# A change to a kernel

A Trainium2 kernel in raw Bass. Each change is traced through the code before it is run; then its result is given, and at the end why.

## The inputs

From the reference program:

~~~python
D_MODEL = 2048
BATCH = 1
SEQ = 256
DEPTH = 1
MEM_LEN = 256
NORM_EPS = 1e-6
DA_HEADS = 8
DA_QK_DIM = 64
DA_V_DIM = 2 * DA_QK_DIM
DA_WIDTH = DA_HEADS * DA_V_DIM
Q_BLOCK = 128
HG_HEADS = 8
HG_DK = 128
HG_DV = 128
HG_WIDTH = HG_HEADS * HG_DV
HG_CHUNK = 64
MIX_WIDTH = DA_WIDTH + HG_WIDTH
DA_Q_COLS = DA_HEADS * 2 * DA_QK_DIM
DA_K_COLS = DA_HEADS * 2 * DA_QK_DIM
DA_V_COLS = DA_WIDTH
HG_KEY_COLS = HG_HEADS * HG_DK
HG_VAL_COLS = HG_HEADS * HG_DV
IN_SIZES = (DA_Q_COLS, DA_K_COLS, DA_V_COLS, HG_KEY_COLS, HG_KEY_COLS, HG_VAL_COLS, HG_VAL_COLS)
IN_COLS = sum(IN_SIZES)
IN_SPLITS = tuple(int(v) for v in np.cumsum(IN_SIZES)[:-1])
REL_BUCKETS = 32
REL_MAX_DIST = 128
CX_HEADS = 4
CX_HEAD_DIM = 128
CX_WIDTH = CX_HEADS * CX_HEAD_DIM
FFN_HIDDEN = ((8 * D_MODEL // 3 + 255) // 256) * 256
N_MIXERS = 2
N_HEADS = 16
HEAD_DIM = 128
N_KV_GROUPS = 4
HEADS_PER_GROUP = N_HEADS // N_KV_GROUPS
CMP_BLOCK = 32
CMP_STRIDE = 16
CMP_HIDDEN = 2 * HEAD_DIM
def setup_inputs(seed=0):
    out = dict(first_inputs(seed))
    for name, value in second_inputs(seed + 1).items():
        if name != "x":
            out[name + "_2"] = value
    return out
def setup_inputs(seed=0):
    import zlib
    import numpy as np
    out = dict(_drawn_inputs(seed))
    spreads = {}
    factors = {'mix_post_g': 3.448,
     'cross_pre_g': 4.381,
     'cross_post_g': 4.263,
     'mem_norm_g': 2.83,
     'ffn_pre_g': 3.685,
     'ffn_post_g': 5.279,
     'da_subln_g': 4.14,
     'hg_onorm_g': 5.927,
     'rel_bias_2': 3.511,
     'mix_norm_g_2': 8.0,
     'ffn_norm_g_2': 6.915,
     'final_norm_g_2': 7.747,
     'cmp_pos_k_2': 8.0,
     'cmp_pos_v_2': 10.162}
    for name, (base, spread) in spreads.items():
        noise = np.random.default_rng([zlib.crc32(name.encode()), seed]).standard_normal(out[name].shape)
        drawn = base * np.exp(spread * noise) if base else spread * noise
        out[name] = __import__('jax').numpy.asarray(drawn.astype(out[name].dtype))
    for name, factor in factors.items():
        out[name] = (out[name] * factor).astype(out[name].dtype)
    return out
~~~

## The kernel

This version passes the check below. Parts that the changes do not touch are left out, as marked.

~~~python
from contextlib import ExitStack
import concourse.bass as bass
from concourse import mybir
F32 = mybir.dt.float32
F32R = mybir.dt.float32r
ALU = mybir.AluOpType
ACT = mybir.ActivationFunctionType
X = mybir.AxisListType.X
P = 128
D = 2048
T = 2
S = T * P
NB = 512
HB = 256
SLOTS = 4
UE = 1024
EPS = 1e-6
DA_H, DA_D = 8, 64
HG_H, HG_D = 8, 128
Q_DA, K_DA, V_DA, F_HG, Q_HG, I_HG, G_HG = (1024 * n for n in range(7))
# ... lines 21 to 26 left out
FH = 5632
PAIRS = FH // NB
# ... lines 29 to 33 left out
NC_, CSTR, CLEN, CHID = 15, 16, 32, 256
# ... lines 35 to 64 left out
def build(nc, a, out):
    ctx = ExitStack()
    with ctx:
        base = (nc.sbuf_base + 31) // 32 * 32
        place = {}
        def at(name, shape, offset, dt=F32):
            return nc.alloc_sbuf_tensor_at(name, shape, dt, offset=base + offset)
        o_raw, o_wh, o_wl = 0, 16384, 32768
        o_ah, o_al = 49152, 65536
        o_x, o_ga, o_gb, o_r = 81920, 98304, 106496, 114688
# ... lines 75 to 78 left out
        act_hi = at("act_hi", [P, 16, S], o_ah, F32R)
        act_lo = at("act_lo", [P, 16, S], o_al, F32R)
# ... lines 81 to 85 left out
        g_b = at("g_b", [P, D], o_gb)
        b_da = at("b_da", [P, DA_H, S], o_ga)
        ff_s = at("ff_s", [P, T, NB], o_ga)
        ff_h = at("ff_h", [P, T, NB], o_ga + 4096)
        ht_hi = at("ht_hi", [P, FKT, S], o_r, F32R)
# ... lines 91 to 97 stand in the diff
        o += 8192
        masks = at("masks", [P, 1024], o); o += 4096
        dec = at("dec", [P, LEVELS, S], o)
        junk_m1 = at("junk_m1", [P, D], o)
# ... lines 102 to 133 left out
        for n in range(2):
            if n == 1:
                post = at("post", [P, 2, CLEN], o); o += 256
# ... lines 137 to 162 left out
        ident = at("ident", [P, P], o); o += 512
# ... lines 164 to 166 left out
        sub_g = at("sub_g", [P, P], o); o += 512
# ... lines 168 to 173 left out
        ss8 = st[:, 96:104].rearrange("p (t c) -> p t c", t=T)
        ss_y = st[:, 104:106]
# ... lines 176 to 180 left out
        ss16 = st[:, 32:64]
# ... lines 182 to 185 left out
        def sem(name):
            return ctx.enter_context(nc.semaphore(name))
        raw_full = [sem(f"raw_full{n}") for n in range(SLOTS)]
        hi_done, lo_done, unit_used = sem("hi_done"), sem("lo_done"), sem("unit_used")
        pair_free = [sem("pair_free0"), sem("pair_free1")]
        consts_in, masks_in, mem_in = sem("consts_in"), sem("masks_in"), sem("mem_in")
        tables_in, ident_in = sem("tables_in"), sem("ident_in")
        x_in = [sem(f"x_in{n}") for n in range(4)]
        ga_in, gb_in, bias_in = sem("ga_in"), sem("gb_in"), sem("bias_in")
        gains_in, gains_turned, gains_ready = sem("gains_in"), sem("gains_turned"), sem("gains_ready")
        chain_a, chain_d, chain_p = sem("act_step"), sem("dve_step"), sem("pool_step")
        tab_ready, bt_ready, bt_sb, bc_sb, bt_stored = (
# ... lines 198 to 210 stand in the diff
            "out2": spec(a["nsa_w_out_2"], 8, 4),
            "ff2": spec(a["ffn_w_in_2"], 8, 22), "fo2": spec(a["ffn_w_out_2"], 22, 4),
        }
        at_unit, at_pair = 0, [0, 0]
        for name, s in gemms.items():
            s["u0"], s["pair0"] = at_unit, list(at_pair)
# ... lines 217 to 225 stand in the diff
            assert at_unit % SLOTS == 0
        def bodies(eng, s, body, step=2):
            n = s["chunks"]
# ... lines 229 to 234 left out
        def sp_unit(sp, cyc, j, src, n=UE, shape=2):
            sp.wait_ge(lo_done, (cyc + j // SLOTS) * SLOTS + j % SLOTS + 1)
            sp.dma_start(raw[:, j % SLOTS, 0:n].rearrange("p (k n) -> p k n", k=shape), src)\
              .then_inc(raw_full[j % SLOTS], 16)
        def act_unit(act, cyc, j, n=UE):
            act.wait_ge(raw_full[j % SLOTS], (cyc + j // SLOTS) * 16 + 16)
            act.wait_ge(unit_used, (cyc + j // SLOTS) * SLOTS + j % SLOTS + 1)
            nc.scalar.activation(wh[:, j % SLOTS, 0:n], raw[:, j % SLOTS, 0:n], ACT.Copy).then_inc(hi_done, 1)
        def dve_unit(dve, cyc, j, n=UE):
            dve.wait_ge(hi_done, (cyc + j // SLOTS) * SLOTS + j % SLOTS + 1)
            nc.vector.tensor_tensor(wl[:, j % SLOTS, 0:n], raw[:, j % SLOTS, 0:n],
                                    wh[:, j % SLOTS, 0:n].bitcast(F32), ALU.subtract).then_inc(lo_done, 1)
        def pe_unit(pe, cyc, j, pair, hi, lo, k0, first, last):
            pe.wait_ge(lo_done, SLOTS + (cyc + j // SLOTS) * SLOTS + j % SLOTS + 1)
            for k in range(2):
                whk = wh[:, j % SLOTS, k * NB:(k + 1) * NB]
                wlk = wl[:, j % SLOTS, k * NB:(k + 1) * NB]
                for t in range(T):
                    dst = g[:, 2 * pair + t, :]
                    h = hi[:, k0 + k, t * P:(t + 1) * P]
                    l = lo[:, k0 + k, t * P:(t + 1) * P]
                    nc.tensor.matmul(dst, h, whk, start=(first and k == 0), stop=False)
                    nc.tensor.matmul(dst, h, wlk, start=False, stop=False)
                    ins = nc.tensor.matmul(dst, l, whk, start=False, stop=(last and k == 1))
            ins.then_inc(unit_used, 1)
        def used(s, chunk):
            return SLOTS + s["u0"] + s["units"] * (chunk + 1)
        def cyc_of(s, i):
            return s["u0"] // SLOTS + i * (2 * s["units"] // SLOTS)
        def sp_gemm(sp, name, col=lambda c: c * NB):
# ... lines 265 to 270 left out
        def act_gemm(act, name, evac, turn=None, held=None, hold=False, also={}, done=0):
# ... lines 272 to 297 left out
        def act_copy_out(act, name, dst, norm=None):
            s = gemms[name]
            def evac(i, c):
                chunk = 2 * i + c
                act.wait_ge(unit_used, used(s, chunk))
                if norm is None:
                    nc.scalar.activation(dst(chunk), g[:, 2 * (c % 2):2 * (c % 2) + 2, :], ACT.Copy)\
                      .then_inc(pair_free[c % 2], 1)
                    return
                act.wait_ge(rstd_done, NORM[norm] + 1)
                for t in range(T):
                    ins = nc.scalar.activation(dst(chunk)[:, t, :], g[:, 2 * (c % 2) + t, :], ACT.Copy,
                                               scale=rstd(norm)[:, t:t + 1])
                ins.then_inc(pair_free[c % 2], 1)
            return evac
        def act_squares_out(act, name, post, junk):
            s = gemms[name]
            def evac(i, c):
                chunk = 2 * i + c
                act.wait_ge(unit_used, used(s, chunk))
                for t in range(T):
                    nc.scalar.activation(junk[:, c % 2, t, :], g[:, 2 * (c % 2) + t, :], ACT.Square,
                                         accum_out=ss8[:, t, bass.ds(chunk, 1)]).then_inc(ss_done, 1)
            return evac
        def act_squares_x(act, name, junk):
            s = gemms[name]
            def evac(i, c):
                chunk = 2 * i + c
                act.wait_ge(pair_free[c % 2], s["pair0"][c % 2] + i + (2 if c >= 0 else 1))
                for t in range(T):
                    nc.scalar.activation(junk[:, c % 2, t, :], x[:, t, bass.ds(chunk * NB, NB)], ACT.Square,
                                         accum_out=ss8[:, t, bass.ds(chunk, 1)]).then_inc(ss_done, 1)
            return evac
        def dve_gemm(dve, name, evac=None, turn=None, also={}, done=0):
# ... lines 332 to 352 left out
        def dve_scale_out(dve, name, post, y, gains):
            s = gemms[name]
            def evac(i, c, last=False):
                chunk = 2 * i + c
                dve.wait_ge(ss_done, SS[post] + T * chunk + T)
                if last:
                    link_d(dve, nc.vector.tensor_reduce(ss_y, ss8, X, ALU.add))
                    nc.vector.tensor_scalar(ss_y, ss_y, 1.0 / D, EPS, ALU.mult, ALU.add).then_inc(var_done, 1)
                dve.wait_ge(gb_in, 16 * gains)
                nc.vector.tensor_tensor(y[:, bass.ds(2 * chunk, 2), :, :],
                                        g[:, 2 * (c % 2):2 * (c % 2) + 2, :].rearrange("p t (b n) -> p b t n", b=2),
                                        g_b[:, bass.ds(chunk * NB, NB)].rearrange("p (b o n) -> p b o n", b=2, o=1)
                                        .broadcast_to([P, 2, T, HB]), ALU.mult).then_inc(pair_free[c % 2], 1)
                if last:
                    dve_rstd(dve, post)
# ... lines 368 to 373 stand in the diff
                chunk = 2 * i + c
                dve.wait_ge(unit_used, used(s, chunk))
                xc = x[:, :, bass.ds(chunk * NB, NB)]
                nc.vector.tensor_tensor(xc, g[:, 2 * (c % 2):2 * (c % 2) + 2, :], xc, ALU.add).then_inc(pair_free[c % 2], 1)
            return evac
        def pe_gemm(pe, name, hi=None, lo=None, turn=None, also={}):
            s = gemms[name]
            hi, lo = (act_hi, act_lo) if hi is None else (hi, lo)
            def body(i, chunks, first):
                for j in range(chunks * s["units"]):
                    c, u = j // s["units"], j % s["units"]
                    if u == 0:
                        pe.wait_ge(pair_free[c], s["pair0"][c] + i + 1)
# ... lines 387 to 393 left out
        NORM, SS = {}, {}
        at_ss = 0
        for n, parts in (("n1", 2), ("nmem", 2), ("post1", 8), ("ncx", 2), ("postcx", 8), ("nff", 2), ("postff", 8),
                         ("n2", 2), ("nff2", 2), ("nfin", 8)):
            NORM[n], SS[n] = len(NORM), at_ss
# ... lines 399 to 408 stand in the diff
            return st[:, 72 + 2 * NORM[name]:74 + 2 * NORM[name]]
        def act_squares(act, name, src, junk):
            for t in range(T):
                nc.scalar.activation(junk[t], src[:, t, :], ACT.Square, accum_out=ss[:, t:t + 1]).then_inc(ss_done, 1)
        def act_sqrt(act, name, sums=ss):
            act.wait_ge(var_done, NORM[name] + 1)
            nc.scalar.activation(rstd(name), sums, ACT.Sqrt).then_inc(sqrt_done, 1)
        def dve_var(dve, name):
            dve.wait_ge(ss_done, SS[name] + 2)
            nc.vector.tensor_scalar(ss, ss, 1.0 / D, EPS, ALU.mult, ALU.add).then_inc(var_done, 1)
        def dve_rstd(dve, name):
            dve.wait_ge(sqrt_done, NORM[name] + 1)
            nc.vector.reciprocal(rstd(name), rstd(name)).then_inc(rstd_done, 1)
            dve.wait_ge(rstd_done, NORM[name] + 1)
        def dve_add_block(dve, name, b):
            if name in ADDED:
                post, _, y = ADDED[name]
# ... lines 426 to 465 left out
        def pe_turn_bank(pe, name, b):
            n, src, ready = TURNS[name]
            bank = BANKS[name] + b
            ready(pe, b)
            if bank >= 4:
                pe.wait_ge(lo_evac, bank - 3)
            for k in range(2):
                for t in range(T):
                    ins = nc.tensor.transpose(m[:, bank % 4, (2 * k + t) * P:(2 * k + t + 1) * P], src(2 * b + k, t),
                                              ident[:, :])
            ins.then_inc(turned, 1)
        def act_turn_bank(act, name, b):
            bank = BANKS[name] + b
            act.wait_ge(turned, bank + 1)
            src = m[:, bank % 4, :].rearrange("p (k n) -> p k n", k=2)
            if name not in GAIN:
                nc.scalar.activation(act_hi[:, 2 * b:2 * b + 2, :], src, ACT.Copy).then_inc(hi_evac, 1)
                return
            act.wait_ge(gains_ready, 1)
            for k in range(2):
                gk = g_cols[:, 16 * GAIN[name] + 2 * b + k:16 * GAIN[name] + 2 * b + k + 1]
                ins = nc.scalar.activation(act_hi[:, 2 * b + k, :], src[:, k, :], ACT.Copy, scale=gk)
            ins.then_inc(hi_evac, 1)
        def dve_turn_bank(dve, name, b):
            bank = BANKS[name] + b
            dve.wait_ge(hi_evac, bank + 1)
            src = m[:, bank % 4, :].rearrange("p (k n) -> p k n", k=2)
            hi = act_hi[:, 2 * b:2 * b + 2, :].bitcast(F32)
            if name not in GAIN:
                nc.vector.tensor_tensor(act_lo[:, 2 * b:2 * b + 2, :], src, hi, ALU.subtract).then_inc(lo_evac, 1)
                return
            for k in range(2):
                gk = g_cols[:, 16 * GAIN[name] + 2 * b + k:16 * GAIN[name] + 2 * b + k + 1]
                ins = nc.vector.scalar_tensor_tensor(out=act_lo[:, 2 * b + k, :], in0=src[:, k, :], scalar=gk,
                                                     in1=hi[:, k, :], op0=ALU.mult, op1=ALU.subtract)
            ins.then_inc(lo_evac, 1)
        def x_rows(k, t):
            return x[:, t, k * P:(k + 1) * P]
        def after_add(name):
            return lambda pe, b: pe.wait_ge(x_done, ADDED[name][1] + 2 * b + 2)
        def after_out2(pe, b):
            c, s = b // 2, gemms["out2"]
            pe.wait_ge(pair_free[c % 2], s["pair0"][c % 2] + c // 2 + 2)
# ... lines 509 to 515 stand in the diff
            "n2": (8, x_rows, after_add("n2")),
            "mix2": (8, lambda k, t: p2[:, t, k * P:(k + 1) * P],
                     lambda pe, b: [pe.wait_ge(n_kept[l], N_H // 2 + 1) for l in LANES]),
            "nff2": (8, x_rows, after_out2),
        }
        count = {"a": 0, "d": 0}
        def turned_in(pe, name, n=8):
            pe.wait_ge(lo_evac, BANKS[name] + n)
        def link_d(dve, ins):
            count["d"] += 1
            ins.then_inc(chain_d, 1)
            dve.wait_ge(chain_d, count["d"])
# ... lines 528 to 620 left out
        hg_summed, hg_far, hg_out, hg_kept = sem("hg_summed"), sem("hg_far"), sem("hg_out"), sem("hg_kept")
# ... lines 622 to 764 left out
        def dve_hg(dve):
# ... lines 766 to 771 left out
            def head(s, h, i, c):
                def units(first, n):
# ... lines 774 to 805 left out
                for t in range(T):
# ... lines 807 to 813 left out
                    nc.vector.tensor_reduce(at3[:, t, :], mp[:, :].rearrange("p (l s) -> p s l", l=8), X, ALU.add)\
                      .then_inc(hg_summed, 1)
                units(9, 3)
# ... lines 817 to 823 stand in the diff
        da_max, da_exp, da_mixed, da_back = (lane_sems(n) for n in ("da_max", "da_exp", "da_mixed", "da_back"))
        da_at, da_out, da_kept = (lane_sems(n) for n in ("da_at", "da_out", "da_kept"))
        da_q, da_k, da_qk, da_sc, da_w = [q_s, q_s1], [k_s, k_s1], [bq, bq1], [sc_da, sc_da1], [at3, at31]
        lam_step = sem("lam_step")
        mix_sq, mix_var, mix_sqrt, mix_done = sem("mix_sq"), sem("mix_var"), sem("mix_sqrt"), sem("mix_done")
        def dve_lambda(dve):
# ... lines 830 to 833 left out
            nc.vector.tensor_scalar(sub_g[:, :], sub_g[:, :], 1.0 - LAM_INIT, None, ALU.mult).then_inc(lam_step, 1)
# ... lines 835 to 840 left out
        def pool_da(pool):
            pool.wait_ge(hg_kept, HG_H + 1)
            pool.wait_ge(pair_free[1], gemms["in1b"]["pair0"][1] + 4)
            with pool.Fori(0, DA_H // 2) as i:
                for l in LANES:
                    pool.wait_ge(da_turned[l], i + 1)
# ... lines 847 to 885 stand in the diff
                act.sem_inc(da_kept[l], 1)
# ... lines 887 to 907 stand in the diff
            steps = count["d"]
            n_steps = 5 * 2
            def link(i, k, ins):
                ins.then_inc(chain_d, 1)
                dve.wait_ge(chain_d, steps + i * n_steps + k + 1)
            with dve.Fori(0, DA_H // 2) as i:
                for l in LANES:
                    dve.wait_ge(da_scored[l], i + 1)
# ... lines 916 to 925 stand in the diff
                    nc.vector.tensor_reduce(nmx_l[l][:, 2:4], s1, X, ALU.max, negate=True).then_inc(da_max[l], 1)
                for l in LANES:
                    rc_, sc_ = rc_l[l], da_sc[l]
# ... lines 929 to 931 left out
                    nc.vector.tensor_scalar(sc_[:, P:S], sc_[:, P:S], rc_[:, 1:2], None, ALU.mult).then_inc(chain_d, 1)
                    link(i, 5 + 4 * l, nc.vector.tensor_scalar(sc_[:, 2 * S:3 * S], sc_[:, 2 * S:3 * S], rc_[:, 3:4], None,
                                                               ALU.mult))
                    nc.vector.scalar_tensor_tensor(out=sc_[:, 0:P], in0=sc_[:, 0:P], scalar=rc_[:, 0:1], in1=sc_[:, P:S],
                                                   op0=ALU.mult, op1=ALU.add).then_inc(da_mixed[l], 1)
# ... lines 937 to 969 stand in the diff
        cx_staged, cx_turned, cx_copied, cx_scored = sem("cx_staged"), sem("cx_turned"), sem("cx_copied"), sem("cx_scored")
        cx_max, cx_exp, cx_soft, cx_back = sem("cx_max"), sem("cx_exp"), sem("cx_soft"), sem("cx_back")
        cx_pt, cx_out, cx_kept = sem("cx_pt"), sem("cx_out"), sem("cx_kept")
        CX_SCALE = P ** -0.5
        def pool_cx(pool):
            pool.wait_ge(pair_free[0], gemms["cq"]["pair0"][0] + 2)
            pool.wait_ge(pair_free[1], gemms["ckv"]["pair0"][1] + 2)
            with pool.Fori(0, CX_H) as h:
                pool.wait_ge(cx_turned, h + 1)
                nc.gpsimd.tensor_copy(xq_s[:, :, :], qx[:, :, bass.ds(h * P, P)]).then_inc(cx_staged, 1)
                nc.gpsimd.tensor_copy(xk_s[:, :, :], p1[:, :, bass.ds(h * P + KV, P)]).then_inc(cx_staged, 1)
# ... lines 981 to 1006 left out
        def act_cx(act):
            act.sem_inc(cx_kept, 1)
            with act.Fori(0, CX_H) as h:
# ... lines 1010 to 1012 left out
                for t in range(T):
                    nc.scalar.activation(xp[:, t, :], m[:, 1, t * S:(t + 1) * S], ACT.Exp, bias=nmx[:, 2 + t:3 + t],
                                         scale=CX_SCALE, accum_out=sm[:, t:t + 1]).then_inc(cx_exp, 1)
# ... lines 1016 to 1047 left out
        BLK_BANKS = ((1, 2), (3, 0))
# ... lines 1049 to 1203 left out
        def n_unit(fn, eng, gi, hj, streams, first, n=1, **kw):
# ... lines 1205 to 1207 left out
        def n_split(fn, eng, gi, hj, streams, first, n=1):
            if streams:
                for u in range(4 * hj + first + AHEAD, 4 * hj + first + AHEAD + n):
                    fn(eng, nr["u0"] // SLOTS + 2 * gi, u)
# ... lines 1212 to 1287 left out
        def act_n(act):
            for l in LANES:
                act.sem_inc(n_kept[l], 1)
            def group(gi, streams):
                for hj in range(HPG // 2):
# ... lines 1293 to 1301 left out
                    for l in LANES:
                        sc_ = n_sc[l]
                        act.wait_ge(n_max[l], i + 1)
                        for o1, w, n in SEG:
                            nc.scalar.activation(sc_[:, o1:o1 + w], sc_[:, o1:o1 + w], ACT.Exp, bias=nmx_l[l][:, n:n + 1],
                                                 accum_out=sm_l[l][:, n:n + 1]).then_inc(n_exp[l], 1)
# ... lines 1308 to 1314 left out
                    if hj == 1 and streams:
                        act.wait_ge(unit_used, used(nr, gi))
                        for t in range(T):
                            ins = nc.scalar.activation(p2[:, t, bass.ds(gi * NB + NB, NB)], g[:, t, :], ACT.Copy,
                                                       scale=rstd("n2")[:, t:t + 1])
# ... lines 1320 to 1326 left out
        def dve_n(dve):
# ... lines 1328 to 1330 left out
            def link(i, k, ins):
                ins.then_inc(chain_d, 1)
                dve.wait_ge(chain_d, steps + i * n_steps + k + 1)
            def group(gi, streams):
                for hj in range(HPG // 2):
                    i = gi * 2 + hj
                    n_split(dve_unit, dve, gi, hj, streams, 0)
                    for l in LANES:
# ... lines 1339 to 1341 left out
                        s0 = sc_[:, 0:S].rearrange("p (i n) -> p i n", i=2)
                        s1 = sc_[:, S:3 * S].rearrange("p (i n) -> p i n", i=2)
# ... lines 1344 to 1348 left out
                        link(i, 2 * l, nc.vector.tensor_tensor(s1, bk[2].rearrange("p (i n) -> p i n", i=2),
                                                               bias.broadcast_to([P, 2, S]), ALU.add))
                        mx = nmx_l[l][:, 0:6].rearrange("p (t b) -> p t b", b=3)
                        nc.vector.tensor_reduce(mx[:, :, 0], sc, X, ALU.max, negate=True)
# ... lines 1353 to 1359 stand in the diff
                        link(i, 4 + 2 * l, nc.vector.tensor_scalar(rc_[:, 0:6], sm_l[l][:, 0:6], 1e-30, None, ALU.max))
                        link(i, 5 + 2 * l, nc.vector.reciprocal(rc_[:, 0:6], rc_[:, 0:6]))
                        gv = gate[:, :, :].rearrange("p t (b h) -> p t b h", b=3)[:, :, :, bass.ds(2 * i + l, 1)]
                        nc.vector.tensor_tensor(rc_[:, 0:6].rearrange("p (t b) -> p t b", b=3),
                                                rc_[:, 0:6].rearrange("p (t b) -> p t b", b=3),
                                                gv.rearrange("p t b o -> p t (b o)"), ALU.mult).then_inc(n_gated[l], 1)
                        dve.wait_ge(n_gated[l], i + 1)
# ... lines 1367 to 1373 stand in the diff
            return bass.AP(tensor=ap1.tensor, offset=ap1.offset, ap=[[0, P], [1, n]])
        block = ctx.enter_context(nc.Block())
        @block.sync
        def _(sp):
# ... lines 1378 to 1381 left out
            sp.dma_start(ident[:, :], a["c_ident"]).then_inc(ident_in, 16)
            sp.dma_start(x[:, :, 0:NB], a["x"].rearrange("(t p) d -> p t d", p=P)[:, :, 0:NB]).then_inc(x_in[0], 16)
# ... lines 1384 to 1386 left out
                sp.dma_start(x[:, :, n * NB:(n + 1) * NB], a["x"].rearrange("(t p) d -> p t d", p=P)[:, :, n * NB:(n + 1) * NB])\
                  .then_inc(x_in[n], 16)
            sp_gemm(sp, "in1f", lambda c: c * NB + F_HG)
            sp_gemm(sp, "in1g", lambda c: c * NB + G_HG)
# ... lines 1391 to 1396 stand in the diff
            sp_gemm_cols(sp, "ff1")
            sp_gemm(sp, "fo1")
            sp_gemm(sp, "in2c", lambda c: c * NB + KC)
# ... lines 1400 to 1406 left out
            for t in range(T):
                sp.wait_ge(fin_done, t + 1)
# ... lines 1409 to 1411 left out
        def _(pool):
# ... lines 1413 to 1415 left out
            for n, k in enumerate(("lambda_q1", "lambda_k1", "lambda_q2", "lambda_k2")):
                pool.dma_start(lam4[:, n, :], bcast(a[k], DA_D)).then_inc(consts_in, 16)
# ... lines 1418 to 1421 left out
            rows = bt[:, :]
            skewed = bass.AP(tensor=rows.tensor, offset=rows.offset + P - 1, ap=[list(rows.ap[0]), [-1, P], [1, S]])
            pool.dma_start(dram_bias, skewed).then_inc(bt_stored, 16)
            pool_hg(pool)
            pool.wait_ge(bt_stored, 16)
            pool.wait_ge(lo_evac, BANKS["nmem"] + 8)
            pool.dma_start(b_da[:, :, :], dram_bias[0:DA_H].rearrange("h p k -> p h k")).then_inc(bias_in, 16)
            pool.dma_start(g_b[:, :], bcast(a["mix_post_g"], D)).then_inc(gb_in, 16)
            pool_da(pool)
            pool.wait_ge(pair_free[1], gemms["out1"]["pair0"][1] + 3)
            pool.dma_start(g_b[:, :], bcast(a["cross_post_g"], D)).then_inc(gb_in, 16)
            pool_cx(pool)
            pool.wait_ge(pair_free[1], gemms["co"]["pair0"][1] + 3)
            pool.dma_start(g_b[:, :], bcast(a["ffn_post_g"], D)).then_inc(gb_in, 16)
            pool.wait_ge(lo_evac, BANKS["n2"] + 8)
            for n, k in enumerate(("cmp_pos_k_2", "cmp_pos_v_2")):
                pool.dma_start(pos_s[:, n, :], a[k]).then_inc(cmp_in, 16)
            for n, k in enumerate(("cmp_w2_k_2", "cmp_w2_v_2")):
                pool.dma_start(w2[:, n, :, :], a[k].rearrange("(k p) d -> p k d", p=P)).then_inc(cmp_in, 16)
            pool.wait_ge(unit_used, SLOTS + cp["u0"] + 12)
            pool.dma_start(b_n[:, :, :], dram_bias[DA_H:DA_H + N_H].rearrange("h p k -> p h k")).then_inc(bias_in, 16)
            pool_n(pool)
            pool.wait_ge(lo_evac, BANKS["ff2"] + 2 * PAIRS)
            pool.dma_start(g_a[:, :], bcast(a["final_norm_g_2"], D)).then_inc(ga_in, 16)
        @block.tensor
        def _(pe):
# ... lines 1448 to 1459 left out
            nc.tensor.transpose(g[:, 2, 0:6 * 16], g_rows[:, :], ident[0:6 * 16, 0:6 * 16]).then_inc(gains_turned, 1)
            pe.wait_ge(gains_ready, 1)
            pe.wait_ge(bt_sb, 1)
            pe.wait_ge(bc_sb, 1)
            pe_gemm(pe, "in1f", turn="n1")
# ... lines 1465 to 1470 stand in the diff
            pe_cx(pe)
            pe_gemm(pe, "co", turn="cx")
            pe_ffn_in(pe, "ff1", "nff")
# ... lines 1474 to 1487 left out
        def _(act):
# ... lines 1489 to 1491 left out
            nc.scalar.activation(bt[:, :], g[0:24, 0, :], ACT.Copy).then_inc(bt_sb, 1)
# ... lines 1493 to 1499 left out
            act_gemm(act, "in1q", act_copy_out(act, "in1q", lambda c: p1[:, :, bass.ds(c * NB + Q_HG, NB)], "n1"),
                     held=lambda: g_out(1, -1), also=with_q)
            act_lambda(act)
# ... lines 1503 to 1511 stand in the diff
            act_cx(act)
            act_gemm(act, "co", act_squares_out(act, "co", "postcx", junk_r), "cx", done=SLOTS)
            act_sqrt(act, "postcx", ss_y)
# ... lines 1515 to 1531 left out
        def _(dve):
# ... lines 1533 to 1539 left out
            with_g, with_q = dve_gates(dve)
            dve_gemm(dve, "in1f", turn="n1")
            dve_gemm(dve, "in1g", also=with_g)
            dve_gemm(dve, "in1q", also=with_q)
# ... lines 1544 to 1552 stand in the diff
            dve_gemm(dve, "co", dve_scale_out(dve, "co", "postcx", y_r, 2), "cx", done=SLOTS)
            dve_ffn_in(dve, "ff1", "nff")
            dve_gemm(dve, "fo1", dve_scale_out(dve, "fo1", "postff", y_a, 3))
            dve_gemm(dve, "in2c", turn="n2")
# ... lines 1557 to 1598 left out
~~~

## The check

Each version is built for the chip and then run in the instruction-level simulator with its race detector on. The run must end, and the outputs must be finite and agree with the reference within bounds. A version can fail by a data race, a semaphore race, a deadlock, NaN or inf, wrong values, a read of memory that it has not written, or a refusal by the build. The simulator fills memory that was never written with NaN and refuses most reads of bytes that still belong to an earlier tile.

## Change 1, to the kernel above

~~~diff
--- before.py
+++ after.py
@@ -91,7 +91,7 @@
         ht_lo = at("ht_lo", [P, FKT, S], o_r + FKT * S * 4, F32R)
         junk_r = at("junk_r", [P, 2, T, NB], o_r)
         junk_x = at("junk_x", [P, T, D], o_r + 16384)
-        y_r = at("y_r", [P, 8, T, HB], o_r + 45056)
+        y_r = at("y_r", [P, 8, T, HB], o_r + 57344)
         p1 = at("p1", [P, T, IN1], o_r)
         o = o_r + 57344
         kk = at("kk", [P, T, 1024], o)
@@ -198,13 +198,14 @@
             sem("tab_ready"), sem("bt_ready"), sem("bt_sb"), sem("bc_sb"), sem("bt_stored"))
         ss_done, var_done, sqrt_done, rstd_done = sem("ss_done"), sem("var_done"), sem("sqrt_done"), sem("rstd_done")
         turned, hi_evac, lo_evac = sem("turned"), sem("hi_evac"), sem("lo_evac")
-        x_done, fin_done = sem("x_done"), sem("fin_done")
+        x_done, y_scaled, fin_done = sem("x_done"), sem("y_scaled"), sem("fin_done")
         out_done = sem("out_done")
         def spec(w, units, chunks):
             return {"w": w.rearrange("(k p) n -> p k n", p=P), "units": units, "chunks": chunks}
         gemms = {
             "in1f": spec(a["w_in"], 8, 2), "in1g": spec(a["w_in"], 8, 2), "in1q": spec(a["w_in"], 8, 4), "in1b": spec(a["w_in"], 8, 6),
-            "ckv": spec(a["w_ckv"], 8, 2), "out1": spec(a["w_out"], 8, 4), "cq": spec(a["w_cq"], 8, 1), "co": spec(a["w_co"], 2, 4),
+            "ckv": spec(a["w_ckv"], 8, 2), "out1h": spec(a["w_out"], 4, 4), "out1": spec(a["w_out"], 4, 4),
+            "cq": spec(a["w_cq"], 8, 1), "co": spec(a["w_co"], 2, 4),
             "ff1": spec(a["w_ffn_in"], 8, 22), "fo1": spec(a["w_ffn_out"], 22, 4),
             "in2c": spec(a["nsa_w_in_2"], 8, 2), "in2k": spec(a["nsa_w_in_2"], 8, 4), "cmp": {"units": 20, "chunks": 0},
             "in2q": spec(a["nsa_w_in_2"], 8, 1), "in2r": spec(a["nsa_w_in_2"], 8, 3),
@@ -217,9 +218,9 @@
             if name == "cmp":
                 at_unit += 20
                 at_pair = [at_pair[0] + 1, at_pair[1] + 1]
-            elif name == "in2r":
-                at_unit += 24
-                at_pair = [at_pair[0] + 3, at_pair[1]]
+            elif name in ("out1h", "in2r"):
+                at_unit += s["units"] * s["chunks"]
+                at_pair = [at_pair[0] + s["chunks"], at_pair[1]]
             else:
                 at_unit += s["units"] * s["chunks"]
                 at_pair = [at_pair[0] + (s["chunks"] + 1) // 2, at_pair[1] + s["chunks"] // 2]
@@ -368,6 +369,38 @@
                     dve.wait_ge(pair_free[0], s["pair0"][0] + s["chunks"] // 2 + 1)
                     dve.wait_ge(pair_free[1], s["pair0"][1] + s["chunks"] // 2 + 1)
             return evac
+        def half_of_mixer(chunk):
+            return p1[:, :, bass.ds(chunk * NB + Q_HG, NB)]
+        def act_squares_y(act, name, y, junk):
+            s = gemms[name]
+            def evac(i, c):
+                chunk = 2 * i + c
+                act.wait_ge(pair_free[c % 2], s["pair0"][c % 2] + i + (2 if c >= 0 else 1))
+                for t in range(T):
+                    nc.scalar.activation(junk[:, c % 2, t, :].rearrange("p (b n) -> p b n", b=2),
+                                         y[:, bass.ds(2 * chunk, 2), t, :], ACT.Square,
+                                         accum_out=ss8[:, t, bass.ds(chunk, 1)]).then_inc(ss_done, 1)
+            return evac
+        def dve_halves_out(dve, name, post, y, gains):
+            s = gemms[name]
+            def evac(i, c, last=False):
+                chunk = 2 * i + c
+                yc = y[:, bass.ds(2 * chunk, 2), :, :]
+                dve.wait_ge(unit_used, used(s, chunk))
+                nc.vector.tensor_tensor(yc, g[:, 2 * (c % 2):2 * (c % 2) + 2, :].rearrange("p t (b n) -> p b t n", b=2),
+                                        half_of_mixer(chunk).rearrange("p t (b n) -> p b t n", b=2), ALU.add)\
+                  .then_inc(pair_free[c % 2], 1)
+                dve.wait_ge(ss_done, SS[post] + T * chunk + T)
+                if last:
+                    link_d(dve, nc.vector.tensor_reduce(ss_y, ss8, X, ALU.add))
+                    nc.vector.tensor_scalar(ss_y, ss_y, 1.0 / D, EPS, ALU.mult, ALU.add).then_inc(var_done, 1)
+                dve.wait_ge(gb_in, 16 * gains)
+                nc.vector.tensor_tensor(yc, yc, g_b[:, bass.ds(chunk * NB, NB)].rearrange("p (b o n) -> p b o n", b=2, o=1)
+                                        .broadcast_to([P, 2, T, HB]), ALU.mult).then_inc(y_scaled, 1)
+                if last:
+                    dve_rstd(dve, post)
+                    dve.wait_ge(y_scaled, 4)
+            return evac
         def dve_add_out(dve, name):
             s = gemms[name]
             def evac(i, c, last=False):
@@ -399,10 +432,11 @@
             at_ss += parts
         BANKS = {}
         bank_at = 0
-        for n, banks in (("n1", 8), ("nmem", 8), ("mix1", 8), ("ncx", 8), ("cx", 2), ("nff", 8), ("ff1", 2 * PAIRS),
+        for n, banks in (("n1", 8), ("nmem", 8), ("mixh", 4), ("mix1", 4), ("ncx", 8), ("cx", 2), ("nff", 8), ("ff1", 2 * PAIRS),
                          ("n2", 8), ("mix2", 8), ("nff2", 8), ("ff2", 2 * PAIRS)):
             BANKS[n] = bank_at
             bank_at += banks
+        BANKS["mixh"] -= 4
         GAIN = {"n1": 0, "nmem": 1, "ncx": 2, "nff": 3, "n2": 4, "nff2": 5}
         ADDED = {"ncx": ("post1", 0, y_r), "nff": ("postcx", 16, y_r), "n2": ("postff", 32, y_a)}
         def rstd(name):
@@ -509,7 +543,8 @@
         TURNS = {
             "n1": (8, x_rows, lambda pe, b: pe.wait_ge(x_in[b // 2], 16)),
             "nmem": (8, lambda k, t: memx[:, t, k * P:(k + 1) * P], lambda pe, b: pe.wait_ge(mem_in, 16)),
-            "mix1": (8, lambda k, t: mixed_rows(k, t), lambda pe, b: pe.wait_ge(mix_done, 2 if b < 4 else 4)),
+            "mixh": (8, lambda k, t: mixed_rows(k, t), lambda pe, b: pe.wait_ge(mix_done, 2)),
+            "mix1": (4, lambda k, t: mixed_rows(k, t), lambda pe, b: pe.wait_ge(mix_done, 4)),
             "ncx": (8, x_rows, after_add("ncx")),
             "cx": (2, lambda k, t: qx[:, t, k * P:(k + 1) * P], lambda pe, b: pe.wait_ge(cx_kept, CX_H + 1)),
             "nff": (8, x_rows, after_add("nff")),
@@ -817,7 +852,7 @@
             hg_heads(dve, head, dve_turn_bank)
             count["d"] += HG_H
         LANES = range(2)
-        banks = [m, g]
+        banks = [[m[:, 0, :], m[:, 1, :], m[:, 2, :]], [m[:, 3, :], g[:, 2, :], g[:, 3, :]]]
         def lane_sems(name):
             return [sem(f"{name}{l}") for l in LANES]
         da_staged, da_turned, da_copied, da_scored = (lane_sems(n) for n in ("da_staged", "da_turned", "da_copied", "da_scored"))
@@ -847,39 +882,48 @@
                     for dst, col in ((da_q[l], Q_DA), (da_k[l], K_DA)):
                         nc.gpsimd.tensor_copy(dst[:, :, :], p1[:, :, bass.ds((2 * i + l) * P + col, P)])\
                           .then_inc(da_staged[l], 1)
+        oh = gemms["out1h"]
+        def sp_half(sp):
+            with sp.Fori(0, DA_H // 2) as i:
+                for u in range(4):
+                    sp_unit(sp, oh["u0"] // SLOTS + i, u, oh["w"][:, 8 + 2 * u:10 + 2 * u, bass.ds(i * NB, NB)])
         def pe_da(pe):
             pe.wait_ge(hg_kept, HG_H + 1)
             for l in LANES:
                 pe.sem_inc(da_turned[l], 1)
             with pe.Fori(0, DA_H // 2) as i:
+                pe.wait_ge(pair_free[0], oh["pair0"][0] + i + 1)
                 for l in LANES:
                     pe.wait_ge(da_staged[l], 2 * i + 2)
                     pe.wait_ge(da_kept[l], i + 1)
                     for n, src in enumerate((da_q[l], da_k[l])):
                         for t in range(T):
-                            ins = nc.tensor.transpose(banks[l][:, 0, (2 * n + t) * P:(2 * n + t + 1) * P], src[:, t, :],
+                            ins = nc.tensor.transpose(banks[l][0][:, (2 * n + t) * P:(2 * n + t + 1) * P], src[:, t, :],
                                                       ident[:, :])
                     ins.then_inc(da_turned[l], 1)
+                pe_unit(pe, oh["u0"] // SLOTS + i, 0, 0, act_hi, act_lo, 8, True, False)
                 for l in LANES:
                     pe.wait_ge(da_copied[l], i + 1)
                     for q0, keys in ((0, P), (P, S)):
                         for j in range(2):
                             r = slice(j * DA_D, (j + 1) * DA_D)
-                            ins = nc.tensor.matmul(banks[l][:, 1 + j, q0:q0 + keys], da_qk[l][r, q0:q0 + P],
+                            ins = nc.tensor.matmul(banks[l][1 + j][:, q0:q0 + keys], da_qk[l][r, q0:q0 + P],
                                                    da_qk[l][r, S:S + keys], start=(q0 == 0), stop=(q0 != 0),
                                                    skip_group_check=True)
                     ins.then_inc(da_scored[l], 1)
+                for u in range(1, 4):
+                    pe_unit(pe, oh["u0"] // SLOTS + i, u, 0, act_hi, act_lo, 8 + 2 * u, False, u == 3)
                 for l in LANES:
                     pe.wait_ge(da_mixed[l], 2 * i + 2)
                     for n, o1 in enumerate((0, S, S + P)):
-                        ins = nc.tensor.transpose(banks[l][:, 3, n * P:(n + 1) * P], da_sc[l][:, o1:o1 + P], ident[:, :])
+                        ins = nc.tensor.transpose(banks[l][0][:, n * P:(n + 1) * P], da_sc[l][:, o1:o1 + P], ident[:, :])
                     ins.then_inc(da_back[l], 1)
                 for l in LANES:
                     pe.wait_ge(da_at[l], i + 1)
                     v = [p1[:, t, bass.ds((2 * i + l) * P + V_DA, P)] for t in range(T)]
-                    nc.tensor.matmul(banks[l][:, 0, 0:P], da_w[l][:, 0, :], v[0], start=True, stop=True)
-                    nc.tensor.matmul(banks[l][:, 0, P:S], da_w[l][:, 1, :], v[0], start=True, stop=False)
-                    nc.tensor.matmul(banks[l][:, 0, P:S], da_w[l][:, 2, :], v[1], start=False, stop=True)\
+                    nc.tensor.matmul(banks[l][1][:, 0:P], da_w[l][:, 0, :], v[0], start=True, stop=True)
+                    nc.tensor.matmul(banks[l][1][:, P:S], da_w[l][:, 1, :], v[0], start=True, stop=False)
+                    nc.tensor.matmul(banks[l][1][:, P:S], da_w[l][:, 2, :], v[1], start=False, stop=True)\
                       .then_inc(da_out[l], 1)
         def act_da(act):
             for l in LANES:
@@ -887,21 +931,26 @@
             with act.Fori(0, DA_H // 2) as i:
                 for l in LANES:
                     act.wait_ge(da_turned[l], i + 2)
-                    nc.scalar.activation(da_qk[l][:, :], banks[l][:, 0, :], ACT.Copy).then_inc(da_copied[l], 1)
+                    nc.scalar.activation(da_qk[l][:, :], banks[l][0], ACT.Copy).then_inc(da_copied[l], 1)
                 for l in LANES:
                     act.wait_ge(da_max[l], 2 * i + 2)
                     for n, (o1, w) in enumerate(((0, P), (P, P), (S, S), (2 * S, S))):
                         nc.scalar.activation(da_sc[l][:, o1:o1 + w], da_sc[l][:, o1:o1 + w], ACT.Exp,
                                              bias=nmx_l[l][:, n:n + 1], accum_out=sm_l[l][:, n:n + 1])\
                           .then_inc(da_exp[l], 1)
+                for u in range(4, 7):
+                    act_unit(act, oh["u0"] // SLOTS + i, u)
                 for l in LANES:
                     act.wait_ge(da_back[l], i + 1)
-                    nc.scalar.activation(da_w[l][:, :, :], banks[l][:, 3, 0:3 * P].rearrange("p (a n) -> p a n", a=3), ACT.Copy)\
+                    nc.scalar.activation(da_w[l][:, :, :], banks[l][0][:, 0:3 * P].rearrange("p (a n) -> p a n", a=3), ACT.Copy)\
                       .then_inc(da_at[l], 1)
+                act.wait_ge(unit_used, used(oh, i))
+                nc.scalar.activation(half_of_mixer(i), g[:, 0:2, :], ACT.Copy).then_inc(pair_free[0], 1)
+                act_unit(act, oh["u0"] // SLOTS + i, 7)
                 for l in LANES:
                     act.wait_ge(da_out[l], i + 1)
                     nc.scalar.activation(p1[:, :, bass.ds((2 * i + l) * P, P)],
-                                         banks[l][:, 0, 0:S].rearrange("p (t d) -> p t d", t=T), ACT.Copy)\
+                                         banks[l][1][:, 0:S].rearrange("p (t d) -> p t d", t=T), ACT.Copy)\
                       .then_inc(da_kept[l], 1)
         def dve_da(dve):
             dve.wait_ge(bias_in, 16)
@@ -916,10 +965,11 @@
                     bias = b_da[:, bass.ds(2 * i + l, 1), :]
                     s0 = da_sc[l][:, 0:S].rearrange("p (i n) -> p i n", i=2)
                     s1 = da_sc[l][:, S:3 * S].rearrange("p (i n) -> p i n", i=2)
-                    nc.vector.scalar_tensor_tensor(out=s0, in0=banks[l][:, 1:3, 0:P], scalar=DA_D ** -0.5,
+                    pair = (m[:, 1:3, :], g[:, 2:4, :])[l]
+                    nc.vector.scalar_tensor_tensor(out=s0, in0=pair[:, :, 0:P], scalar=DA_D ** -0.5,
                                                    in1=bias[:, :, P:S].broadcast_to([P, 2, P]),
                                                    op0=ALU.mult, op1=ALU.add)
-                    link(i, l, nc.vector.scalar_tensor_tensor(out=s1, in0=banks[l][:, 1:3, P:P + S], scalar=DA_D ** -0.5,
+                    link(i, l, nc.vector.scalar_tensor_tensor(out=s1, in0=pair[:, :, P:P + S], scalar=DA_D ** -0.5,
                                                               in1=bias.broadcast_to([P, 2, S]),
                                                               op0=ALU.mult, op1=ALU.add))
                     nc.vector.tensor_reduce(nmx_l[l][:, 0:2], s0, X, ALU.max, negate=True).then_inc(da_max[l], 1)
@@ -937,33 +987,37 @@
                     nc.vector.scalar_tensor_tensor(out=sc_[:, S:2 * S], in0=sc_[:, S:2 * S], scalar=rc_[:, 2:3],
                                                    in1=sc_[:, 2 * S:3 * S], op0=ALU.mult, op1=ALU.add)\
                       .then_inc(da_mixed[l], 1)
+                for u in range(4, 8):
+                    dve_unit(dve, oh["u0"] // SLOTS + i, u)
             count["d"] += DA_H // 2 * n_steps
         HALVES = ((Q_DA, K_DA), (Q_HG, I_HG))
-        def act_mix_norm(act):
-            for l in LANES:
-                act.wait_ge(da_kept[l], DA_H // 2 + 1)
-            act.wait_ge(hg_kept, HG_H + 1)
-            for src, junk in HALVES:
-                nc.scalar.activation(p1[:, :, junk:junk + 1024], p1[:, :, src:src + 1024], ACT.Square).then_inc(mix_sq, 1)
-            act.wait_ge(mix_var, 1)
-            nc.scalar.activation(ss16, ss16, ACT.Sqrt).then_inc(mix_sqrt, 1)
-        def dve_mix_norm(dve):
-            s3 = ss16.rearrange("p (n t h) -> p n t h", n=2, t=T)
-            for n, (src, junk) in enumerate(HALVES):
-                dve.wait_ge(mix_sq, n + 1)
-                link_d(dve, nc.vector.tensor_reduce(
-                    s3[:, n], p1[:, :, junk:junk + 1024].rearrange("p t (h d) -> p t h d", d=P), X, ALU.add))
-            nc.vector.tensor_scalar(ss16, ss16, 1.0 / P, EPS, ALU.mult, ALU.add).then_inc(mix_var, 1)
-            dve.wait_ge(mix_sqrt, 1)
-            link_d(dve, nc.vector.reciprocal(ss16, ss16))
-            for n, (src, junk) in enumerate(HALVES):
-                for t in range(T):
-                    rows = p1[:, t, src:src + 1024].rearrange("p (h d) -> p h d", d=P)
-                    scale = s3[:, n, t, :].rearrange("p (h o) -> p h o", o=1).broadcast_to([P, 8, P])
-                    gain = (p1[:, t, G_HG:G_HG + 1024].rearrange("p (h d) -> p h d", d=P) if n else
-                            sub_g[:, :].rearrange("p (o d) -> p o d", o=1).broadcast_to([P, 8, P]))
-                    link_d(dve, nc.vector.tensor_tensor(rows, rows, scale, ALU.mult))
-                    nc.vector.tensor_tensor(rows, rows, gain, ALU.mult).then_inc(mix_done, 1)
+        def act_mix_norm(act, n):
+            if n:
+                act.wait_ge(hg_kept, HG_H + 1)
+            else:
+                for l in LANES:
+                    act.wait_ge(da_kept[l], DA_H // 2 + 1)
+            src, junk = HALVES[n]
+            nc.scalar.activation(p1[:, :, junk:junk + 1024], p1[:, :, src:src + 1024], ACT.Square).then_inc(mix_sq, 1)
+            act.wait_ge(mix_var, 2 - n)
+            nc.scalar.activation(ss16[:, 16 * n:16 * n + 16], ss16[:, 16 * n:16 * n + 16], ACT.Sqrt).then_inc(mix_sqrt, 1)
+        def dve_mix_norm(dve, n):
+            s16 = ss16[:, 16 * n:16 * n + 16]
+            s3 = s16.rearrange("p (t h) -> p t h", t=T)
+            src, junk = HALVES[n]
+            dve.wait_ge(mix_sq, 2 - n)
+            link_d(dve, nc.vector.tensor_reduce(
+                s3, p1[:, :, junk:junk + 1024].rearrange("p t (h d) -> p t h d", d=P), X, ALU.add))
+            nc.vector.tensor_scalar(s16, s16, 1.0 / P, EPS, ALU.mult, ALU.add).then_inc(mix_var, 1)
+            dve.wait_ge(mix_sqrt, 2 - n)
+            link_d(dve, nc.vector.reciprocal(s16, s16))
+            for t in range(T):
+                rows = p1[:, t, src:src + 1024].rearrange("p (h d) -> p h d", d=P)
+                scale = s3[:, t, :].rearrange("p (h o) -> p h o", o=1).broadcast_to([P, 8, P])
+                gain = (p1[:, t, G_HG:G_HG + 1024].rearrange("p (h d) -> p h d", d=P) if n else
+                        sub_g[:, :].rearrange("p (o d) -> p o d", o=1).broadcast_to([P, 8, P]))
+                link_d(dve, nc.vector.tensor_tensor(rows, rows, scale, ALU.mult))
+                nc.vector.tensor_tensor(rows, rows, gain, ALU.mult).then_inc(mix_done, 1)
         def mixed_rows(k, t):
             col = k * P if k < 8 else Q_HG + (k - 8) * P
             return p1[:, t, col:col + P]
@@ -1353,7 +1407,6 @@
                         nc.vector.tensor_reduce(mx[:, 0, 1:3], s0, X, ALU.max, negate=True)
                         link(i, 2 * l + 1, nc.vector.tensor_reduce(mx[:, 1, 1:3], s1, X, ALU.max, negate=True))
                         nc.vector.tensor_scalar(nmx_l[l][:, 0:6], nmx_l[l][:, 0:6], 1e29, None, ALU.min).then_inc(n_max[l], 1)
-                    n_split(dve_unit, dve, gi, hj, streams, 1)
                     for l in LANES:
                         sc_, rc_ = n_sc[l], rc_l[l]
                         dve.wait_ge(n_exp[l], 6 * i + 6)
@@ -1367,7 +1420,7 @@
                         for o1, w, n in SEG:
                             nc.vector.tensor_scalar(sc_[:, o1:o1 + w], sc_[:, o1:o1 + w], rc_[:, n:n + 1], None, ALU.mult)\
                               .then_inc(n_soft[l], 1)
-                    n_split(dve_unit, dve, gi, hj, streams, 2, 2)
+                    n_split(dve_unit, dve, gi, hj, streams, 1, 3)
             n_groups(dve, group)
             count["d"] += N_H // 2 * n_steps
         def bcast(ap1, n):
@@ -1391,6 +1444,7 @@
             sp_gemm(sp, "in1q", lambda c: c * NB + Q_HG)
             sp_gemm(sp, "in1b")
             sp_gemm(sp, "ckv")
+            sp_half(sp)
             sp_gemm(sp, "out1")
             sp_gemm(sp, "cq")
             sp_gemm(sp, "co")
@@ -1465,6 +1519,9 @@
             pe_gemm(pe, "in1g")
             pe_gemm(pe, "in1q")
             pe_hg(pe)
+            for b in range(4, 8):
+                pe_turn_bank(pe, "mixh", b)
+            turned_in(pe, "mixh", 8)
             pe_da(pe)
             pe_gemm(pe, "out1", turn="mix1")
             pe_gemm(pe, "cq", turn="ncx")
@@ -1503,9 +1560,12 @@
             act.wait_ge(bt_stored, 16)
             ahead(act_unit, act, "in1b", SLOTS)
             act_hg(act)
+            act_mix_norm(act, 1)
+            for b in range(4, 8):
+                act_turn_bank(act, "mixh", b)
             act_da(act)
-            act_mix_norm(act)
-            act_gemm(act, "out1", act_squares_out(act, "out1", "post1", junk_r), "mix1", done=SLOTS)
+            act_mix_norm(act, 0)
+            act_gemm(act, "out1", act_squares_y(act, "out1", y_r, junk_r), "mix1", done=SLOTS)
             act_sqrt(act, "post1", ss_y)
             act_gemm(act, "cq", act_copy_out(act, "cq", cols(qx), "ncx"), "ncx")
             ahead(act_unit, act, "co", SLOTS)
@@ -1544,9 +1604,12 @@
             dve_lambda(dve)
             ahead(dve_unit, dve, "in1b", SLOTS)
             dve_hg(dve)
+            dve_mix_norm(dve, 1)
+            for b in range(4, 8):
+                dve_turn_bank(dve, "mixh", b)
             dve_da(dve)
-            dve_mix_norm(dve)
-            dve_gemm(dve, "out1", dve_scale_out(dve, "out1", "post1", y_r, 1), "mix1", done=SLOTS)
+            dve_mix_norm(dve, 0)
+            dve_gemm(dve, "out1", dve_halves_out(dve, "out1", "post1", y_r, 1), "mix1", done=SLOTS)
             dve_gemm(dve, "cq", turn="ncx")
             ahead(dve_unit, dve, "co", SLOTS)
             dve_cx(dve)
~~~

### Trace

1. The hunks, in order.
- `y_r`: offset o_r+45056 becomes o_r+57344.
- New semaphore `y_scaled`. `out1` is split into `out1h` and `out1`, 4 units by 4 chunks each. `out1h` advances only pair 0, by 4.
- New helpers `half_of_mixer`, `act_squares_y`, `dve_halves_out`, on `p1`, `y_r`, `g_b`, `pair_free`, `ss_done`.
- BANKS and TURNS: `mixh` and `mix1`, 4 banks each.
- DA lanes: lane 0 on m0, m1, m2; lane 1 on m3, g2, g3. `out1h` accumulates in g0 and g1 inside the DA loop.
- `act_mix_norm` and `dve_mix_norm` are split by half, over `ss16` and `mix_*`.
- In `dve_n`, one `n_split` moves later.
- Call sites: `sp_half`, the mixh turns, the new evacuations.

2. Is the new `y_r` clear of live data? `p1` is 2·7168·4 = 57344 bytes, so `y_r` starts just past it and covers 16384 bytes: `kk` (8192), `masks` (4096), the first 4096 of `dec`. These look like HG data, and the first `y_r` write follows HG and DA on DVE's own path. The move is needed because `half_of_mixer` reads `p1` columns 4096..6143, which the old placement covered for t=1. `junk_r` covers `p1` t=0 columns 0..2047 only, so it misses them. Some names placed in this area are left out; nothing printed conflicts.

3. Turn banks. n1 is 0, nmem 8, mixh 16 then lowered to 12, mix1 20, ncx 24. Trips b=4..7 give banks 16..19, slots m0..m3, waits `lo_evac` 13..16. `turned_in(pe, "mixh", 8)` waits for 20, so all four m banks are drained before DA. mix1 takes 20..23 and waits `mix_done` 4, which follows act's `da_kept` waits. Could mixh overwrite `act_hi` while ckv matmuls read it? PE matmuls complete in program order, as the Trainium skill's TensorE page states, so `turned` comes after them. Closed.

4. Split norm. n=1 runs first: thresholds 2-n are 1, then 2 for n=0, on `mix_sq`, `mix_var` and `mix_sqrt`. Each half adds two to `mix_done`, so 2 then 4. The `ss16` halves are 48:64 and 32:48 of `st`. The counts agree.

5. Weight stream in DA. With B the cycle base, iteration 0 has PE use units 0..3 while act and DVE convert j=4..7; iteration 3 converts the first four units of `out1`, which matches `done=SLOTS`. SP loads j=0..3 each trip. Does a cycle arise? act units 4..6 need PE units 0..2, which PE issues before `da_mixed`. act's `da_back` needs DVE's `da_mixed`, which DVE issues before its units 4..7. act unit 7 follows `unit_used` for all four units, and DVE's unit 7 waits on it with nothing after it that act needs that trip. No cycle at i=0, 1 or 3.

6. DA PSUM. Bank [0] holds q/k transposes, read by act before `da_copied`; PE waits for that before reusing it for the back transposes. Bank [1] holds scores read by DVE before `da_max`, then the output, written after `da_at`; the next scores follow `da_kept`. g0/g1 are opened by `start=(first and k == 0)` at unit 0 only, and no other group uses those banks. `pair_free[0]` at pair0+i+1 guards each trip, and act's copy increments it. Closed.

7. Half store. act writes `p1` at 4096+512i after `unit_used`; the mixh transposes of those columns finished before `pe_da`, and the I_HG squares were reduced by DVE earlier. Closed by `turned_in`.

8. `dve_halves_out`, chunk by chunk. The add writes `yc` and signals `.then_inc(pair_free[c % 2], 1)`. act squares wait at pair0+i+2, that is, after this add. DVE waits `ss_done`, then multiplies `yc` in place with `.then_inc(y_scaled, 1)`. The add-to-multiply order in `y_r` is closed through act. The trailing `dve.wait_ge(y_scaled, 4)` closes the later reads on DVE.

9. Who else relies on `pair_free` of `out1`? Pool runs `pool.wait_ge(pair_free[1], gemms["out1"]["pair0"][1] + 3)` and then `pool.dma_start(g_b[:, :], bcast(a["cross_post_g"], D))`. The base is pair0+1; chunk 1 makes it +2, chunk 3 makes it +3. In the old `dve_scale_out`, that increment sat on the multiply that reads `g_b`, so +3 meant the last `g_b` read had finished. Now it sits on the add, which does not read `g_b`.

10. Does anything else order that DMA after the chunk 3 multiply? After the add of chunk 3, DVE still waits for two act squares, runs a linked reduction and a scalar op, waits `gb_in`, and only then reads `g_b[:, 1536:2048]`. Pool is released by the add, and its last earlier work is `pool_da`, finished before `out1` begins. It waits on neither `y_scaled` nor `ss_done` nor `rstd_done`. The DMA writes all 2048 columns of `g_b`, including those 512. The write by the DMA and the read by DVE have no ordering edge in either direction.

11. Would the `gb_in` wait help? It is 16·1, met by the first gain load already; the second load only raises it to 32. It orders the read after the first load and not before the second. The suspicion stands.

12. The `dve_n` move: units 1..3 go after the softmax scaling, the same count of units per trip. act's left-out lines decide its exact interleaving; nothing printed shows a cycle.

13. Weighing: the stream, the banks and the split norm are consistent. The fault is the moved `pair_free` increment, which frees `g_b` for the cross gain load while chunk 3 of `out1` has yet to read it. No schedule adds an ordering edge, so the race detector should report it. Wrong values would come only behind that. The forecast is a data race on `g_b`.

Verdict before the run: it fails with a data race (chance of passing: 5 in 100).

### Result

The version failed with a data race.

~~~text
RaceCondition: Single-core race (core 0)
READ(g_b_59) without proper synchronization with prior op WRITE(g_b_59) that updates gb_in to 32, but this READ only waited on gb_in >= 16. The prior op is SDMA packets on SWDGE queue 0 (qPoolDynamic) engines 0,1,2,3,4,5,6,7,8,9,10,11,12,13,14,15 (#12 on engine 0).
Prior Instruction I-1730 :  PL DMACopy wait:S[pair_free1]>=11 out=[dt.float32@g_b_59_set:[[2048, 128], [1, 2048]]] in=[dt.float32@in_cross_post_g_set:[[0, 128], [1, 2048]]] queue=qPoolDynamic mode=Copy oob_is_err=True cce_op=AluOpType.bypass single_packet=False ant_dge_precooked=False  update:S[gb_in]+=16
Current Instruction I-13207 : DVE TensorTensor wait:S[gb_in]>=16 out=[dt.float32@y_r_67_set+3072:[[4096, 128], [1, 1024]]] in=[dt.float32@y_r_67_set+3072:[[4096, 128], [1, 1024]], dt.float32@g_b_59_set+1536:[[2048, 128], [256, 2], [0, 2], [1, 256]]] op=AluOpType.mult  update:S[y_scaled]++1
~~~

## Trying a fix

Step 9 found it: I-1730 loads `cross_post_g` after `pair_free1` reaches 11, which the chunk 3 add raises, while I-13207 still reads `g_b` from column 1536, having waited only for `gb_in` 16. Pool must wait for the last `y_scaled` multiply instead.

~~~diff
--- before.py
+++ after.py
@@ -1483,5 +1483,5 @@
             pool.dma_start(g_b[:, :], bcast(a["mix_post_g"], D)).then_inc(gb_in, 16)
             pool_da(pool)
-            pool.wait_ge(pair_free[1], gemms["out1"]["pair0"][1] + 3)
+            pool.wait_ge(y_scaled, 4)
             pool.dma_start(g_b[:, :], bcast(a["cross_post_g"], D)).then_inc(gb_in, 16)
             pool_cx(pool)
~~~

`y_scaled` rises once per chunk of `out1`, on the multiply that reads `g_b`, so 4 means that all four reads have finished. Nothing before those multiplies needs the second gain load, so no cycle appears. The later loads follow `dve_scale_out`, whose increment still sits on its multiply. The remaining risk is a hidden fault after `out1`: the new place of `y_r` during `co`, or the moved `dve_n` units against left-out lines. Chance of passing: 80 in 100.

The patched version passed the check.

The run confirms that the race is gone and that no other fault shows behind it; the patched version was not run on a chip. The patch cures the fault: the second gain load waits for the last read of `g_b`, as it did before the change, and every part of the change stays. It adds no more order than that. No run tested the other hunks alone, the `y_r` move and the `dve_n` move included.

## Why change 1 failed

The rule comes from the code and the message: a wait that frees a buffer must name an increment that follows the last read of it. Before the change, the increment sat on the reading multiply, so the same wait did protect the gains.

A chip would be exposed too: the Trainium skill's architecture page calls unsynchronised access to one memory a real hazard. Whether the DMA lands early enough there to spoil the read was not tested.

The trace in hindsight. The forecast was right, and steps 9 to 11 decided it. Step 2 leans on left-out names in the `y_r` area, step 3 on where the left-out code issues `ckv`, step 5 on the left-out code that converts the first four units of `out1h`, and step 12 on left-out act lines. The patched version differs from the failing one in the pool wait alone and passes, so in the simulator the `y_r` move, the bank split, the split norm and the `n_split` move hold together; none was run alone.

To carry over. When an evacuation is split into two instructions and its semaphore increment moves to the first, list every waiter on that semaphore and check which operands it was protecting. A buffer read only by the second instruction may have lost its guard.
